# A change to a kernel

A Trainium2 kernel in raw Bass. Each change is traced through the code before it is run; then its result is given, and at the end why.

## The inputs

From the reference program:

~~~python
D_MODEL = 1024
BATCH = 1
SEQ = 128
DEPTH = 2
DEC_BATCH = 1
DEC_SEQ = 256
PAST_LEN = 128
GRID_W = 64
N_MOD = 6
EPS = 1e-6
POOL_WIDTH = 256
POOL_GROUPS = 4
POOL_GROUP_CH = POOL_WIDTH // POOL_GROUPS
POOL_WINDOWS = (2, 4, 8, 16)
SSD_WIDTH = 256
SSD_HEAD_DIM = 64
SSD_HEADS = SSD_WIDTH // SSD_HEAD_DIM
SSD_GROUPS = 2
SSD_STATE = 128
SSD_CONV = 5
SSD_CHUNK = 128
SSD_CONV_CH = SSD_WIDTH + 2 * SSD_GROUPS * SSD_STATE
ATT_HEADS = 4
ATT_HEAD_DIM = 64
ATT_QK = 2 * ATT_HEAD_DIM
ATT_V = 2 * ATT_HEAD_DIM
ATT_WIDTH = ATT_HEADS * ATT_V
Q_BLOCK = 128
ROPE_THETA = 10000.0
MIX_WIDTH = POOL_WIDTH + SSD_WIDTH + ATT_WIDTH
IN_COLS = POOL_WIDTH + SSD_WIDTH + SSD_CONV_CH + 2 * SSD_HEADS + 2 * ATT_HEADS * ATT_QK + ATT_HEADS * ATT_V
PEER_HEADS = 8
PEER_KEYS = 128
PEER_EXPERTS = PEER_KEYS * PEER_KEYS
PEER_TOPK = 16
PEER_QDIM = 256
PEER_HALF = PEER_QDIM // 2
PEER_BLOCK = 128
kernel_name = "hybrid_pool_ssd_diffattn_peer_dit_step"
~~~

The reference program's inputs, by name, type and shape:

~~~text
x_prompt: float32 [1, 128, 1024]
x_sample: float32 [1, 256, 1024]
cache_attn_k: float32 [1, 2, 128, 4, 128]
cache_attn_v: float32 [1, 2, 128, 4, 128]
state_ssd_fwd: float32 [1, 2, 4, 64, 128]
state_ssd_bwd: float32 [1, 2, 4, 64, 128]
c: float32 [1, 1024]
c_ctx: float32 [1024]
mod_w: float32 [2, 1024, 6144]
mod_b: float32 [2, 6144]
norm1_w: float32 [2, 1024]
norm2_w: float32 [2, 1024]
w_in: float32 [2, 1024, 2824]
pool_w: float32 [2, 4, 64, 64]
pool_scale: float32 [2, 256]
ssd_conv_w: float32 [2, 768, 5]
ssd_conv_b: float32 [2, 768]
ssd_A_log: float32 [2, 2, 4]
ssd_dt_bias: float32 [2, 2, 4]
ssd_D: float32 [2, 2, 4]
ssd_norm_w: float32 [2, 256]
attn_lambda: float32 [2, 4, 64]
attn_subln_w: float32 [2, 128]
w_out: float32 [2, 1024, 1024]
peer_wq: float32 [2, 1024, 2048]
peer_keys: float32 [2, 2, 8, 128, 128]
peer_u: float32 [2, 16384, 1024]
peer_v: float32 [2, 16384, 1024]
final_norm_w: float32 [1024]
~~~

## The kernel

This version passes the check below. Parts that the changes do not touch are left out, as marked.

~~~python
from contextlib import ExitStack
import numpy as np
import concourse.bass as bass
from concourse import mybir
ALU = mybir.AluOpType
ACT = mybir.ActivationFunctionType
F32 = mybir.dt.float32
U32 = mybir.dt.uint32
AX_X = mybir.AxisListType.X
P = 128
D = 1024
DB = D // P
# ... lines 13 to 21 left out
PEER_HEADS = 8
# ... lines 23 to 25 left out
CHUNK = 512
# ... lines 27 to 31 left out
QUAD = 32
LAG = 19
GAP = 3
CELLS = ((0, 1, 16), (1, 1, 8), (2, 2, 5), (4, 4, 3), (8, 8, 1))
PACKED = sum(rows * columns for _, rows, columns in CELLS)
# ... lines 37 to 40 left out
W_SLOTS = 2
W_PLACES = 3
MOD_ORDER = (2, 3, 0, 1, 4, 5, 8, 9, 6, 7, 10, 11)
# ... lines 44 to 50 stand in the diff
W_IN = {"pz": (0, 512), "xb0": (512, 512), "xb1": (1024, 264), "q": (1288, 512), "k": (1800, 512), "v": (2312, 512)}
def shape_constants():
    j, i = np.arange(P)[:, None], np.arange(P)[None, :]
    parts = {
# ... lines 55 to 60 left out
        "rows_of": ((np.arange(46)[None, :] - 22 == j % QUAD) & (j % QUAD < 2)).astype(np.float32),
# ... lines 62 to 71 left out
    lam_init = [0.8 - 0.6 * float(np.exp(-0.3 * layer)) for layer in range(DEPTH)]
# ... lines 73 to 86 left out
    return where, np.concatenate(list(parts.values()), 1).astype(np.float32), lat, ctx
# ... lines 88 to 94 left out
    def after(self, name, *key):
        if not self.known:
            return self.sems[name], 1
        return self.sems[name], self.known[name, *key]
EVENTS = """indexed consts_in x_in cond_in cond_ready par_in par_ready bias_in
norms_in mod_whole cache_in init_in band_in keys_in newk newv states_out fw_in y_out
ss h1 rope conv_sum conv dt_abs dt_exp dt_sum dt_ln dta nacs decays rep E M xw enter yo_done silu_z y_n
par_lam lam mx aw o_n h2 x_mid topk_diff topk_exp picked act_done gelu vw acc_free x_new y_ready
pool_step act_step v_step sums o_done h_kept""".split()
def build_pass(nc, io, where, known):
    jobs, events = known or ({}, {})
    stack = ExitStack()
    with stack:
# ... lines 108 to 114 left out
        row_landed = [stack.enter_context(nc.semaphore(f"row_landed{n}")) for n in range(RING + W_SLOTS * DB * CHUNK // D + 33)]
# ... lines 116 to 118 left out
        mark, after = M.mark, M.after
# ... lines 120 to 125 left out
        wring = [sb(f"wring{n}", DB * CHUNK) for n in range(W_SLOTS)]
# ... lines 127 to 129 left out
        mod_rows = sb("mod_rows", CHUNK)
# ... lines 131 to 143 left out
        def c(name, a=0, n=None):
            at, size = where[name]
            return const[:, at + a:at + (size if n is None else a + n)]
# ... lines 147 to 149 left out
        def region(at, n):
            return work[:, at:at + n]
        class Layout:
            pass
# ... lines 154 to 191 left out
        def context_layout(early):
# ... lines 193 to 209 left out
            L.scores = region(12824 if early else 1024, 2048)
# ... lines 211 to 216 left out
            L.best_v = region(9264, 128)
            L.best_p = region(9392, 128).bitcast(U32)
            L.half_p = region(9520, 128).bitcast(U32)
# ... lines 220 to 226 stand in the diff
        mx = [small[:, 24 + 2 * a:26 + 2 * a] for a in range(2)]
        sums = [small[:, 28 + 2 * a:30 + 2 * a] for a in range(2)]
        e_sum = small[:, 32:40]
# ... lines 230 to 247 left out
        def of_layer(layer):
            return slice(QUAD * layer, QUAD * layer + 24)
        def dots_at(k, t):
            return (sum(st.T for st in steps[:k]) + t) % 2 * PICKS
        vw_places = [held[:, :] for held in vw] + [region(16384 + i * CHUNK, CHUNK) for i in range(2)]
# ... lines 253 to 262 left out
        def bank(*key):
            return psum[number(key) % BANKS]
# ... lines 265 to 269 left out
        def take(*key):
            took.append(key)
            return sems["psum_taken", number(key) % BANKS], 1
        def taken(*key):
            return sems["psum_taken", number(key) % BANKS], number(key) // BANKS + 1
        class Step:
            def __init__(self, k):
                self.k, self.layer, self.s = k, k // 2, 1 - k % 2
                self.first = k % 2 == 0
# ... lines 279 to 283 left out
                self.early = k == 1
                self.L = layouts[k]
        steps = [Step(k) for k in range(STEPS)]
# ... lines 287 to 306 stand in the diff
        for n in range(len(chunks)):
            free = range(W_PLACES if n < chunk_no["wq", 0, 3] else W_SLOTS)
            i = min(free, key=lambda i: w_last.get(i, -1))
# ... lines 310 to 313 left out
        def chunk_line(*key):
            return w_places[w_place[chunk_no[key]]][:, 0:DB * W_IN.get(key[0], (0, CHUNK))[1]]
# ... lines 316 to 332 left out
        def spare(views, first, last):
            extra.append((range(len(slots), len(slots) + len(views)), first, last))
# ... lines 335 to 339 left out
        spare([wring[i][:, j * D:(j + 1) * D] for i in range(W_SLOTS) for j in range(DB * CHUNK // D)],
# ... lines 341 to 343 left out
        for n in range(len(stream)):
            free = list(range(RING)) + [i for which, first, last in extra if first <= n < last for i in which]
# ... lines 346 to 350 left out
        left_by = {after_step[STEPS - 3]: ("picked", STEPS - 3, 1),
                   after_step[STEPS - 2]: ("picked", STEPS - 2, 0),
                   after_step[STEPS - 1]: ("picked", STEPS - 1, 1)}
# ... lines 354 to 363 left out
        def _(sp):
            def load(dst, src, name, *key):
                sp.dma_start(dst, src).then_inc(*mark(name, *key, n=16))
            def load_chunk(*key):
                n = chunk_no[key]
                if w_before[n] is not None:
                    sp.wait_ge(*full(*chunks[w_before[n]][1]))
                kind = key[0]
                if kind == "mod":
                    src, at, width = io["mod_w"][key[1]], key[2] * CHUNK, CHUNK
                elif kind in ("wo", "wq"):
                    src, at, width = io["w_out" if kind == "wo" else "peer_wq"][key[1] // 2], key[2] * CHUNK, CHUNK
                else:
                    src, (at, width) = io["w_in"][key[1] // 2], W_IN[kind]
                sp.dma_start(chunk_line(*key), src[:, DB * at:DB * (at + width)]).then_inc(w_landed[w_place[n]], 16)
            def load_params(layer):
                if layer:
                    last = steps[2 * layer - 1]
                    sp.wait_ge(*taken("pm", last.k, 1))
                    sp.wait_ge(*taken("oT", last.k, last.T - 1))
                load(par[:, 0:456], io["params"][layer], "par_in", layer)
            def modulation(layer, order):
                for j in order:
                    load_chunk("mod", layer, j)
# ... lines 388 to 390 left out
            load_chunk("mod", 0, MOD_ORDER[0])
            load_chunk("mod", 0, MOD_ORDER[1])
            for n in range(2):
                load(mod_norm[n][0:56, :], io["mod_norms"][n], "norms_in")
            load(x[2][:, :], io["x_prompt"][0], "x_in", 2)
# ... lines 396 to 402 stand in the diff
                        load_chunk("v", k)
                        for t in range(2):
                            load(x[t][:, :], io["x_sample"][0, t * P:(t + 1) * P, :], "x_in", t)
                    load_params(layer)
                    if k:
                        sp.wait_ge(*after("picked", k - 1, steps[k - 1].T - 1))
                    load(st.L.band, io["band_ctx"], "band_in", k)
                elif not st.early:
                    load_chunk("q", k)
                    load_chunk("k", k)
                if k:
                    load_chunk("v", k)
                load_chunk("xb1", k)
                load_chunk("xb0", k)
                if not st.lat:
                    sp.wait_ge(*taken("k", k, 0))
                    sp.dma_start(io["new_k"][0, layer].rearrange("n h d -> n (h d)"), st.L.qk[0][:, 512:1024])\
                      .then_inc(*mark("newk", layer, n=16))
                load_chunk("pz", k)
                if st.lat:
                    sp.wait_ge(*after("picked", k - 1, steps[k - 1].T - 1))
# ... lines 424 to 429 left out
                    sp.wait_ge(*full("pz", k, st.T - 1))
                    load(st.L.band, io["band_lat"], "band_in", k)
                else:
# ... lines 433 to 439 stand in the diff
                    load_chunk("wq", k, 0)
                if not st.lat:
                    sp.wait_ge(*taken("st", k))
# ... lines 443 to 448 left out
                for cc in range(4):
                    if k or cc:
                        load_chunk("wq", k, cc)
# ... lines 452 to 459 stand in the diff
                else:
                    sp.wait_ge(*after("act_done", st.k, 0, PICKS // LOT - 1))
                final_w = mod_a if st.lat else hn[st.X]
# ... lines 463 to 472 left out
        def _(pool):
            for n, (kind, k, t, r) in enumerate(stream):
# ... lines 475 to 477 left out
                if kind == "v" and r == 0:
                    pool.wait_ge(*after("picked", k, t))
# ... lines 480 to 490 left out
        def _(pe):
            mm, tr = nc.tensor.matmul, nc.tensor.transpose
            def modulation(layer, order):
                if layer == 0 and order[0] == MOD_ORDER[0]:
                    pe.wait_ge(*after("consts_in"))
                    pe.wait_ge(*after("cond_ready"))
                for j in order:
                    p = job(pe, "mod", layer, j)
                    pe.wait_ge(*chunk_landed("mod", layer, j))
                    w = chunk("mod", layer, j)
                    for b in range(DB):
                        g = b % 4 * QUAD
                        ins = mm(p[g:g + QUAD, :], cond3[:, b, :], w[:, b, :], start=(b < 4), stop=(b >= 4))
                    ins.then_inc(*made("mod", layer, j))
                    for done in rows_at(j):
                        add_groups(layer, done)
                    yield ("mod", j)
# ... lines 508 to 514 stand in the diff
                    p = job(pe, name, st.k, vec, half)
                    at = QUAD * st.layer + 2 * (2 * vec + half) + st.s
                    mm(p[:, :], ident[of_layer(st.layer), at:at + 1].broadcast_to([24, P]), mod_rows[of_layer(st.layer), :],
                       start=True, stop=True).then_inc(*made(name, st.k, vec, half))
            def widen_first(st):
                pe.wait_ge(*after("mod_whole", st.layer, 0))
                widen(st, 1, "mod_a")
                widen(st, 0, "mod_b")
            def widen_second(st):
                pe.wait_ge(*after("mod_whole", st.layer, 1))
                widen(st, 2, "mod_g1")
# ... lines 526 to 533 stand in the diff
                for t in range(st.T) if only is None else (only,):
                    pe.wait_ge(*after(("h1", "h2")[which], st.k, t))
                    for half in range(2):
# ... lines 537 to 541 left out
            def project(st, name, n, slot=0, key=None):
# ... lines 543 to 546 left out
                for t in range(st.T):
                    jk = (name, k, t)
                    p = job(pe, *jk)
                    for b in range(DB):
                        ins = mm(p[:, 0:n], st.L.hT[0][:, b, t * P:(t + 1) * P], w[:, b, slot:slot + n],
                                 start=(b == 0), stop=(b == DB - 1))
                    ins.then_inc(*made(*jk))
            def conv_project(st, blocks, key):
                pe.wait_ge(*chunk_landed(*key))
                w = chunk(*key)
                for i, bb in enumerate(blocks):
                    p = job(pe, "xb", st.k, bb)
                    for b in range(DB):
                        ins = mm(p[:, 0:st.N], w[:, b, i * P:(i + 1) * P], st.L.hT[0][:, b, 0:st.N],
                                 start=(b == 0), stop=(b == DB - 1))
                    ins.then_inc(*made("xb", st.k, bb))
            def opening(st):
# ... lines 564 to 568 left out
                pe.wait_ge(*taken("hT1", k, T - 1, 1))
                project(st, "q", CHUNK)
                yield ("in", 0)
                project(st, "k", CHUNK)
                yield ("in", 1)
            def dense(st):
                k, T, N = st.k, st.T, st.N
                project(st, "v", CHUNK)
# ... lines 577 to 584 left out
                project(st, "pz", CHUNK)
# ... lines 586 to 588 left out
                for t in range(T):
                    o = 24 * t
                    mm(p[:, o:o + 4], tri[0], dta[:, 8 * t:8 * t + 4], start=True, stop=True)
                    mm(p[:, o + 4:o + 8], tri[1], dta[:, 8 * t + 4:8 * t + 8], start=True, stop=True)
                    ins = mm(p[:, o + 8:o + 16], ones, dta[:, 8 * t:8 * t + 8], start=True, stop=True)
                ins.then_inc(*made("cum", k))
                for t in range(T):
                    if st.lat:
                        pe.wait_ge(*after("rope", k, t))
                    else:
                        pe.wait_ge(*taken("k", k, t))
# ... lines 600 to 607 left out
                pe.wait_ge(*taken("pz", k, T - 1))
# ... lines 609 to 616 left out
                for pair in range(2):
                    p = job(pe, "pm", k, pair)
                    pe.wait_ge(*taken("pl", k, pair))
# ... lines 620 to 642 left out
                for t in range(T):
# ... lines 644 to 658 left out
                    if st.lat:
                        p = job(pe, "yo", k, t)
                        pe.wait_ge(*after("init_in", st.layer))
                        pe.wait_ge(*taken("st", k))
                        for d in range(2):
                            state = st.L.enter0 if d == t else st.L.enter1
                            for g in range(2):
                                o = d * 256 + g * P
                                ins = mm(p[:, o:o + P], st.L.conv[:, 4 + g, t * P:(t + 1) * P], state[:, o:o + P],
# ... lines 668 to 671 left out
                    for h in range(4):
                        ins = mm(p[:, h * 64:(h + 1) * 64], st.L.mixed[:, h * P:(h + 1) * P], st.L.nat[t][:, h * 64:(h + 1) * 64],
# ... lines 674 to 676 left out
                modulate_at(st, "scanned")
# ... lines 678 to 685 left out
                def scores_of(t, h):
                    for m in range(2):
                        p = job(pe, "s", k, t, h, m)
                        mm(p[:, 0:st.NK], st.L.qT[64 * m:64 * m + 64, h, t * P:(t + 1) * P], st.L.kT[64 * m:64 * m + 64, h, 0:st.NK],
# ... lines 690 to 694 left out
                for i, (t, h) in enumerate(heads):
# ... lines 696 to 702 left out
                    pe.wait_ge(*taken("wT", k, t, h))
                    for kt in range(st.NK // P):
                        v = st.L.v_nat[kt] if kt < T else st.L.v_cached
                        ins = mm(p[:, 0:P], st.L.wT[i % 2][:, kt * P:(kt + 1) * P], v[:, h * P:(h + 1) * P],
# ... lines 707 to 710 left out
                    if t == 0 and h < ATT_HEADS - 1:
                        modulate_at(st, ("head", h))
# ... lines 713 to 721 left out
                pe.wait_ge(*taken("oT", k, T - 1))
                for t in range(T):
                    for cc in range(2):
                        pe.wait_ge(*chunk_landed("wo", k, cc))
                        p = job(pe, "wo", k, t, cc)
                        for b in range(DB):
                            ins = mm(p[:, :], st.L.catT[:, b, t * P:(t + 1) * P], chunk("wo", k, cc)[:, b, :],
# ... lines 729 to 732 left out
                pe.wait_ge(*taken("hT2", k, T - 1, 1))
                for b in range(16):
# ... lines 735 to 737 left out
                    for kb in range(DB):
                        ins = mm(p[:, 0:N], chunk("wq", k, b // 4)[:, kb, (b % 4) * P:(b % 4 + 1) * P], st.L.hT[1][:, kb, 0:N],
                                 start=(kb == 0), stop=(kb == DB - 1))
                    ins.then_inc(*made("pq", k, b))
                    if b % 4 == 3:
# ... lines 743 to 749 stand in the diff
                            b = 4 * i + j
                            key = (b % 2) * PEER_HEADS + b // 2
# ... lines 752 to 763 stand in the diff
                    widen(steps[k], 5, "mod_g2")
                if kind != "v":
                    return
# ... lines 767 to 773 left out
                for _, landed, count in four:
                    pe.wait_ge(landed, count)
                for half in range(2):
                    for j in range(4):
                        at = (r + j) % SHARE * QUAD
                        ins = mm(acc[half][QUAD * j:QUAD * (j + 1), :], w[:, at:at + QUAD],
                                 four[j][0][:, half * CHUNK:(half + 1) * CHUNK], start=(r == 0), stop=(r + 4 == PICKS))
                        if half:
                            ins.then_inc(v_used, 1)
            run_beside(steps, plans, lambda layer: modulation(layer, MOD_ORDER[:4]), opening, dense, gather)
        @block.scalar
        def _(act):
            A = nc.scalar.activation
            def take_rows(layer, j):
# ... lines 788 to 797 stand in the diff
                    ins = A(dst[:, half * CHUNK:(half + 1) * CHUNK], bank(name, st.k, vec, half)[:, :], ACT.Copy)
                    ins.then_inc(*take(name, st.k, vec, half))
            def widen_first(st):
# ... lines 801 to 810 left out
                widen(st, 3, "mod_b", mod_b)
            def modulation(layer):
                for j in MOD_ORDER[:4]:
# ... lines 814 to 822 stand in the diff
            def square(st, which, only=None):
                for t in range(st.T) if only is None else (only,):
                    if which == 0:
# ... lines 826 to 833 left out
                    A(hn[st.X + t][:, :], x[st.X + t][:, :], ACT.Square, accum_out=ss[:, t:t + 1])\
                        .then_inc(*mark("ss", st.k, which, t))
            def turn_h(st, which, only=None):
                name = ("hT1", "hT2")[which]
                for t in range(st.T) if only is None else (only,):
                    for half in range(2):
                        carry(st.L.hT[which][:, 4 * half:4 * half + 4, t * P:(t + 1) * P],
                              bank(name, st.k, t, half)[:, :].rearrange("p (b n) -> p b n", b=4), name, st.k, t, half)
            def opening(st):
# ... lines 843 to 850 left out
                for name, where_to in (("q", 0), ("k", 512)):
                    for t in range(T):
                        carry(st.L.qk[t][:, where_to:where_to + 512], bank(name, k, t)[:, :], name, k, t)
                    yield ("in", where_to // 512)
            def dense(st):
                k, T, N = st.k, st.T, st.N
                for t in range(T):
                    carry(st.L.v_nat[t], bank("v", k, t)[:, :], "v", k, t)
                yield ("in", 2)
                yield "rope"
                for t in range(T):
                    carry(dtraw[:, 8 * t:8 * t + 8], bank("dt", k, t)[:, 0:8], "dt", k, t)
                for b in (4, 5):
                    carry(st.L.xraw[:, b, 2:2 + N], bank("xb", k, b)[:, 0:N], "xb", k, b)
                yield ("in", 3)
                for b in range(4):
                    carry(st.L.xraw[:, b, 2:2 + N], bank("xb", k, b)[:, 0:N], "xb", k, b)
                yield ("in", 4)
                if st.first:
                    act.wait_ge(*after("par_in", st.layer))
                    A(a_log, a_log, ACT.Exp).then_inc(*mark("par_ready", st.layer))
                    act.wait_ge(*after("par_lam", st.layer))
                    A(dot2[:, 0:2], dot2[:, 0:2], ACT.Exp).then_inc(*mark("lam", st.layer))
                act.wait_ge(*after("dt_abs", k))
                A(dt_u[:, 0:8 * T], dt_u[:, 0:8 * T], ACT.Exp, scale=-1.0).then_inc(*mark("dt_exp", k))
                act.wait_ge(*after("dt_sum", k))
                A(dt_u[:, 32:32 + 8 * T], dt_u[:, 16:16 + 8 * T], ACT.Ln).then_inc(*mark("dt_ln", k))
                yield "dt"
                for t in range(T):
                    carry(st.L.pz[t], bank("pz", k, t)[:, :], "pz", k, t)
                yield ("in", 5)
                act.wait_ge(*after("nacs", k))
                A(cumsum[:, 0:24 * T], cumsum[:, 0:24 * T], ACT.Exp).then_inc(*mark("decays", k))
                for t in range(T):
                    for side, dst in enumerate((st.L.qT, st.L.kT)):
                        carry(dst[:, :, t * P:(t + 1) * P],
                              bank("qkT", k, t, side)[:, :].rearrange("p (h n) -> p h n", h=4), "qkT", k, t, side)
                yield "conv"
                for pair in range(2):
                    carry(st.L.pooledT[:, pair, 0:N], bank("pl", k, pair)[:, 0:N], "pl", k, pair)
                if not st.lat:
                    act.wait_ge(*after("newk", st.layer))
                for pair in range(2):
                    carry(st.L.catT[:, pair, 0:N], bank("pm", k, pair)[:, 0:N], "pm", k, pair, scale=pool_s[:, pair:pair + 1])
                modulate_at(st, "summed")
                act.wait_ge(*after("conv_sum", k))
                A(st.L.conv[:, :, 0:N], st.L.conv[:, :, 0:N], ACT.Silu).then_inc(*mark("conv", k))
                for t in range(T):
                    A(st.L.pz[t][:, 256:512], st.L.pz[t][:, 256:512], ACT.Silu).then_inc(*mark("silu_z", k, t))
                for t in range(T):
                    carry(st.L.nat[t], bank("xbn", k, t)[:, :], "xbn", k, t)
                yield "xw"
                if not st.lat:
                    carry(st.L.enter0, bank("st", k)[:, :], "st", k)
                modulate_at(st, "states")
                for t in range(T):
                    yield ("decay", t)
                    for d in range(2):
# ... lines 909 to 911 left out
                        for h in range(4):
                            o = (4 * d + h) * P
                            ins = A(st.L.decay[:, o:o + P], bank("seg", k, t, d)[:, h * P:(h + 1) * P], ACT.Exp,
                                    bias=dt_end[:, 8 * t + 4 * d + h:8 * t + 4 * d + h + 1])
                        ins.then_inc(*take("seg", k, t, d))
                    yield ("seg", t)
                modulate_at(st, "scanned")
                for t in range(T):
                    for b in range(2):
                        act.wait_ge(*full("yT", k, t))
                        ins = A(st.L.catT[:, 2 + b, t * P:(t + 1) * P], bank("yT", k, t)[:, b * P:(b + 1) * P], ACT.Copy,
                                scale=y_w[:, b:b + 1])
                    ins.then_inc(*take("yT", k, t))
                yield "y"
                heads = [(t, h) for t in range(T) for h in range(ATT_HEADS)]
                def exps(i):
                    t, h = heads[i]
                    act.wait_ge(*after("mx", k, t, h))
                    for m in range(2):
                        A(st.L.prob[i % 2][m][:, 0:st.NK], bank("s", k, t, h, m)[:, 0:st.NK], ACT.Exp,
                          bias=mx[i % 2][:, m:m + 1], scale=ATT_SCALE,
                          accum_out=sums[i % 2][:, m:m + 1]).then_inc(*take("s", k, t, h, m))
                exps(0)
                for i, (t, h) in enumerate(heads):
# ... lines 936 to 938 left out
                    carry(st.L.wT[i % 2][:, 0:st.NK], bank("wT", k, t, h)[:, 0:st.NK], "wT", k, t, h)
                    if h == 0 and t:
                        act.wait_ge(*full("oT", k, t - 1))
                    carry(st.L.o_nat[:, h * P:(h + 1) * P], bank("o", k, t, h)[:, 0:P], "o", k, t, h)
                    if t == 0 and h < ATT_HEADS - 1:
                        modulate_at(st, ("head", h))
                    if i == len(heads) - 1:
                        widen_second(st)
                    if h == ATT_HEADS - 1:
                        act.wait_ge(*full("oT", k, t))
                        A(st.L.catT[:, 4:8, t * P:(t + 1) * P], bank("oT", k, t)[:, :].rearrange("p (b n) -> p b n", b=4),
                          ACT.Copy, scale=subln_s).then_inc(*take("oT", k, t))
# ... lines 951 to 957 left out
                for b in range(16):
                    carry(st.L.pqT[:, b, 0:N], bank("pq", k, b)[:, 0:N], "pq", k, b)
                    if b % 4 == 3:
                        yield ("wq", b // 4)
                for t in range(T):
                    for i in range(4):
                        if t and i == 0:
# ... lines 965 to 976 stand in the diff
                        act.wait_ge(*after("x_new", k - 1, steps[k - 1].T - 1))
                    widen(steps[k], 5, "mod_g2", mod_g2)
                if kind != "g":
# ... lines 980 to 982 left out
                A(dots[:, at:at + LOT], dots[:, at:at + LOT], ACT.Gelu_apprx_tanh).then_inc(*mark("gelu", k, t, i))
            act.wait_ge(*after("cond_in"))
            A(cond[:, :], cond[:, :], ACT.Silu).then_inc(*mark("cond_ready"))
            run_beside(steps, plans, modulation, opening, dense, gather)
        @block.vector
        def _(dve):
# ... lines 989 to 995 left out
            def inverse_rms(out, sq, n):
# ... lines 997 to 1005 left out
                for _ in range(3):
# ... lines 1007 to 1018 left out
            def take_rows(layer, j):
                lane = of_layer(layer)
                for done in rows_at(j):
                    if layer == 0 and done == MOD_ORDER[0]:
                        dve.wait_ge(*after("bias_in"))
                    dve.wait_ge(*full("modr", layer, done))
                    V.tensor_tensor(mod_rows[lane, :], mod_rows[lane, :], bank("modr", layer, done)[lane, :], ALU.add)\
                        .then_inc(*take("modr", layer, done))
                    dve.wait_ge(*taken("modr", layer, done))
                    for n in range(2):
                        if done == MOD_LAST[n]:
                            dve.wait_ge(*after("norms_in"))
                            V.scalar_tensor_tensor(mod_rows[lane, :], mod_rows[lane, :], c("scales", n, 1)[lane, :],
                                                   mod_norm[n][lane, :], ALU.add, ALU.mult).then_inc(*mark("mod_whole", layer, n))
                            dve.wait_ge(*after("mod_whole", layer, n))
            def modulation(layer):
                for j in MOD_ORDER[:4]:
# ... lines 1036 to 1044 stand in the diff
                    dve.wait_ge(*after("ss", st.k, which, t))
                    inverse_rms(rstd[:, t:t + 1], ss[:, t:t + 1], D)
                    h = hn[st.X + t][:, :]
                    dve.wait_ge(*taken("mod_a", st.k, 4 if which else 1, 1))
                    d(V.scalar_tensor_tensor(h, x[st.X + t][:, :], rstd[:, t:t + 1], mod_a[:, :], ALU.mult, ALU.mult))
                    settle()
                    dve.wait_ge(*taken("mod_b", st.k, 3 if which else 0, 1))
                    V.tensor_tensor(h, h, mod_b[:, :], ALU.add).then_inc(*mark(name, st.k, t))
            def rounds(values, n, width, top, index, t, at):
                for r in range(2):
                    for b in range(n):
                        d(V.max(top[:, b * TOPK + 8 * r:b * TOPK + 8 * r + 8], values[:, b * width:(b + 1) * width]))
                    settle()
                    for b in range(n):
                        d(V.max_index(index[:, b * TOPK + 8 * r:b * TOPK + 8 * r + 8],
                                      top[:, b * TOPK + 8 * r:b * TOPK + 8 * r + 8], values[:, b * width:(b + 1) * width]))
                    settle()
                    if r == 0:
                        for b in range(n):
                            d(V.match_replace(values[:, b * width:(b + 1) * width], top[:, b * TOPK:b * TOPK + 8],
                                              values[:, b * width:(b + 1) * width], LOWEST))
                        settle()
                    yield ("choose", t, at + r)
# ... lines 1068 to 1071 left out
            def choose(st, t):
                k = st.k
                for i in range(4):
                    dve.wait_ge(*taken("ps", k, t, i))
                yield from rounds(st.L.scores, 2 * PEER_HEADS, P, st.L.top_v, st.L.top_i, t, 0)
# ... lines 1077 to 1080 left out
                cd, first = st.L.cand.rearrange("p (h n) -> p h n", h=PEER_HEADS), 0
                for row, n, m in CELLS:
                    wide = [P, PEER_HEADS, n, m]
                    d(V.tensor_tensor(cd[:, :, first:first + n * m].rearrange("p h (a b) -> p h a b", b=m),
                                      tv[:, :, 0, row:row + n].unsqueeze(3).broadcast_to(wide),
                                      tv[:, :, 1, 0:m].unsqueeze(2).broadcast_to(wide), ALU.add))
                    first += n * m
                settle()
                yield from rounds(st.L.cand, PEER_HEADS, PACKED, st.L.best_v, st.L.best_p, t, 2)
# ... lines 1090 to 1092 left out
                first = 0
                for row, n, m in CELLS:
                    starts = [first + m * i for i in range(1, n + (row + n < TOPK))]
                    first += n * m
# ... lines 1097 to 1151 left out
                V.tensor_tensor(gates[:, at:at + PICKS].rearrange("p (h k) -> p h k", h=PEER_HEADS), bv,
                                e_sum.unsqueeze(2).broadcast_to([P, PEER_HEADS, TOPK]), ALU.mult)\
                    .then_inc(*mark("picked", k, t))
                dve.wait_ge(*after("picked", k, t))
# ... lines 1156 to 1162 left out
            def dense(st):
                k, T, N = st.k, st.T, st.N
                yield ("in", 2)
                if st.lat:
                    for t in range(T):
                        dve.wait_ge(*taken("q", k, t))
                        dve.wait_ge(*taken("k", k, t))
# ... lines 1170 to 1205 left out
                dve.wait_ge(*taken("dt", k, T - 1))
# ... lines 1207 to 1233 left out
                for b in range(CONV_BLOCKS):
                    dve.wait_ge(*taken("xb", k, b))
# ... lines 1236 to 1252 left out
                V.tensor_copy(cs[:, :, 0:16], cp[:, :, 0:16]).then_inc(*take("cum", k))
                dve.wait_ge(*taken("cum", k))
# ... lines 1255 to 1261 left out
                for s in range(2):
                    t = s if st.lat else 0
                    dve.wait_ge(*taken("xbn", k, t))
# ... lines 1265 to 1268 left out
                if st.lat:
# ... lines 1270 to 1276 left out
                    V.tensor_tensor(st.L.enter1, st.L.enter1, bank("st", k)[:, :], ALU.add).then_inc(*take("st", k))
                    dve.wait_ge(*taken("st", k))
                yield "xw"
                modulate_at(st, "states")
                for t in range(T):
# ... lines 1282 to 1286 left out
                    for s in range(2):
                        dve.wait_ge(*taken("seg", k, t, s))
# ... lines 1289 to 1300 left out
                    V.memset(dot2[:, 2:3], 0.0).then_inc(*take("cb", k, t))
# ... lines 1302 to 1306 left out
                    if st.lat:
                        dve.wait_ge(*full("yo", k, t))
                        V.tensor_tensor(st.L.decay[:, 0:512].rearrange("p (h n) -> p h n", h=8),
                                        bank("yo", k, t)[:, :].rearrange("p (h n) -> p h n", h=8),
                                        cs[:, t, 0:8].unsqueeze(2).broadcast_to([P, 8, 64]), ALU.mult)\
                            .then_inc(*take("yo", k, t))
                        dve.wait_ge(*taken("yo", k, t))
# ... lines 1314 to 1318 left out
                    V.tensor_tensor(st.L.y_nat[t], st.L.y_nat[t], bank("y", k, t)[:, 0:256], ALU.add).then_inc(*take("y", k, t))
                    dve.wait_ge(*taken("y", k, t))
# ... lines 1321 to 1328 left out
                modulate_at(st, "scanned")
                yield "y"
                heads = [(t, h) for t in range(T) for h in range(ATT_HEADS)]
                def row_max(i):
                    t, h = heads[i]
                    for m in range(2):
                        dve.wait_ge(*full("s", k, t, h, m))
                        d(V.reduce_max(mx[i % 2][:, m:m + 1], bank("s", k, t, h, m)[:, 0:st.NK], AX_X))
# ... lines 1337 to 1340 left out
                for i, (t, h) in enumerate(heads):
                    yield ("head", i)
                    for m in range(2):
                        dve.wait_ge(*taken("s", k, t, h, m))
# ... lines 1345 to 1354 left out
                    if t == 0 and h < ATT_HEADS - 1:
                        modulate_at(st, ("head", h))
                    if h == ATT_HEADS - 1:
                        dve.wait_ge(*taken("o", k, t, h))
# ... lines 1359 to 1367 left out
                dve.wait_ge(*taken("mod_g1", k, 2, 1))
                for t in range(T):
                    for cc in range(2):
                        tmp = st.L.mixed if cc == 0 else st.L.xw
                        g = mod_g1[:, cc * CHUNK:(cc + 1) * CHUNK]
                        xt = x[st.X + t][:, cc * CHUNK:(cc + 1) * CHUNK]
                        dve.wait_ge(*full("wo", k, t, cc))
                        V.tensor_tensor(tmp, bank("wo", k, t, cc)[:, :], g, ALU.mult).then_inc(*take("wo", k, t, cc))
                        dve.wait_ge(*taken("wo", k, t, cc))
# ... lines 1377 to 1382 left out
                for i in range(4):
                    yield ("wq", i)
                yield ("ps", 0)
# ... lines 1386 to 1393 stand in the diff
                    dve.wait_ge(v_used, used_after["v", k, t, (q - deep + 1) * SHARE - 1])
                elif k == STEPS - 1 and t:
                    dve.wait_ge(v_used, used_after["v", k, t - 1, PICKS - (deep - 1 - q) * SHARE - 1])
# ... lines 1397 to 1403 left out
            def gather(kind, k, t, i):
# ... lines 1405 to 1431 left out
                elif kind == "v":
                    pass
                else:
                    dve.wait_ge(v_used, used_after["v", k, t, PICKS - 1])
                    dve.wait_ge(*taken("mod_g2", k, 5, 1))
                    for a in range(2):
                        d(V.tensor_tensor(acc[a][:, :], acc[a][:, :], mod_g2[:, a * CHUNK:(a + 1) * CHUNK], ALU.mult))
                    settle()
                    for a in range(2):
                        xt = x[n][:, a * CHUNK:(a + 1) * CHUNK]
# ... lines 1442 to 1447 left out
                    if st.layer == DEPTH - 1:
                        for a in range(2):
                            xt = x[n][:, a * CHUNK:(a + 1) * CHUNK]
# ... lines 1451 to 1461 left out
            run_beside(steps, plans, modulation, opening, dense, gather)
    assert sorted(map(str, took)) == sorted(map(str, numbers)), "each psum job is taken once"
    return numbers, M.reached
def previous_tile(steps, k, t):
    if t:
        return k, t - 1
    return k - 1, steps[k - 1].T - 1
# ... lines 1469 to 1476 stand in the diff
    names += [(("in", 2), 7 * T), ("rope", 0)]
    names += [(("in", i), w * T) for i, w in ((3, 4.5), (4, 7))]
    names += [("dt", 4), (("in", 5), 7 * T), ("conv", 7), ("xw", 9)]
# ... lines 1480 to 1486 left out
    for t in range(T):
        names += [(("ps", t), 6)]
        names += [(("choose", t, i), w) for i, w in enumerate((15, 10, 9, 5, 8, 3, 5, 10))]
        names += [(("exp", t), 2)]
    return names
BESIDE_LATENT = {
# ... lines 1493 to 1497 left out
    ("wq", 3): "u31 v13", ("ps", 0): "g1 v14", ("choose", 0, 0): "w1 s4 s5 v15", ("choose", 0, 1): "v16",
    ("choose", 0, 2): "v17 v18", ("choose", 0, 3): "v19", ("choose", 0, 4): "v20", ("choose", 0, 5): "v21",
    ("choose", 0, 6): "s6 v22", ("choose", 0, 7): "v23", ("ps", 1): "v24", ("choose", 1, 0): "s7 v25 v26",
    ("choose", 1, 1): "v27", ("choose", 1, 2): "v28", ("choose", 1, 4): "v29", ("choose", 1, 5): "v30",
    ("choose", 1, 6): "v31", ("exp", 1): "x0"}
BESIDE_OPENING = {"h": "u0 u1", ("in", 0): "u2 u3 u4", ("in", 1): "u5", ("in", 2): "u6 u7", ("in", 3): "u8 u9", ("in", 4): "u10"}
def beside_latent(st, early):
    texts = dict(BESIDE_LATENT) if early else BESIDE_LATENT | BESIDE_OPENING | {"dt": "u11"}
    return {name: [(word[0], st.k, 0, int(word[1:])) for word in text.split()] for name, text in texts.items()}
def events_two(st):
# ... lines 1508 to 1511 left out
    for t in range(st.T):
        first = t * per
        behind = first + LAG + t * GAP
        for i in range(per):
            put(first + i, 0, "u", st.k, t, i)
            put(behind + i, 4, "v", st.k, t, i)
        for c in range(PICKS // LOT):
            put(first + (c + 1) * lots - 1, 1, "g", st.k, t, c)
            put(first + (c + 1) * lots, 2, "w", st.k, t, c)
        for q in range(PICKS // SHARE):
            put(behind + q * SHARE // UNIT - 2, 3, "s", st.k, t, q)
        put(behind + per + 1, 5, "x", st.k, t, 0)
    return [event for slot in sorted(at) for _, event in sorted(at[slot], key=lambda e: e[0])]
ROOM = 0.8
EARLY = 8
def spread(plan, names, events):
    whole, so_far, done = sum(w for _, w in names), 0.0, 0
# ... lines 1529 to 1534 left out
def gather_plans(steps):
    plans, left = [], []
    for k in range(len(steps) + 1):
        names = pauses_of(steps[k]) if k < len(steps) else []
        labels = [name for name, _ in names]
        plan = {}
        def part(first, last):
            return names[labels.index(first):labels.index(last) + 1]
        if k and k < len(steps) and steps[k].T == 2:
            beside = beside_latent(steps[k - 1], steps[k].early)
            plan = {name: beside.get(name, []) for name in labels}
            left = events_two(steps[k])
            spread(plan, part(("ps", 1), ("exp", 1)), left[:EARLY])
# ... lines 1548 to 1559 left out
    return plans
BEFORE = {("wq", 1): ("start",), ("wq", 2): ("h",), ("ps", 0): (("in", 0), ("in", 1))}
def run_beside(steps, plans, modulation, opening, dense, gather):
# ... lines 1563 to 1572 stand in the diff
            yield name
            for expected in BEFORE.get(name, ()) if ahead else ():
                assert next(ahead) == expected
        if ahead:
            assert next(ahead, None) is None
    for k, plan in enumerate(plans):
# ... lines 1579 to 1581 left out
        if k < len(steps):
# ... lines 1583 to 1586 left out
            assert seen == [n for n, _ in pauses_of(steps[k])], seen
# ... lines 1588 to 1596 left out
def laid_out(inputs):
    arrays = {name: inputs[name] for name in PLAIN}
    for name, widths in (("w_in", [width for _, width in W_IN.values()]), ("mod_w", [CHUNK] * 12),
                         ("w_out", [CHUNK] * 2), ("peer_wq", [CHUNK] * 4)):
        arrays[name] = by_chunks(inputs[name], widths)
    mod_bias = np.zeros((56, CHUNK), np.float32)
    mod_norms = np.ones((2, 56, CHUNK), np.float32)
    for layer in range(DEPTH):
        for s in range(2):
            first = QUAD * layer + s
            mod_bias[first:first + 24:2] = inputs["mod_b"][layer].reshape(12, CHUNK)
            for n, name in enumerate(("norm1_w", "norm2_w")):
                for half, j in enumerate(MOD_SCALES[2 * n:2 * n + 2]):
                    mod_norms[n, first + 2 * j] = inputs[name][layer, half * CHUNK:(half + 1) * CHUNK]
# ... lines 1611 to 1644 left out
def kernel(**inputs):
    import concourse.bacc as bacc
    from concourse.bass_utils import run_bass_kernel_spmd
# ... lines 1648 to 1651 left out
    for _ in range(2):
# ... lines 1653 to 1656 left out
~~~

## The check

Each version is built for the chip and then run in the instruction-level simulator with its race detector on. The run must end, and the outputs must be finite and agree with the reference within bounds. A version can fail by a data race, a semaphore race, a deadlock, NaN or inf, wrong values, a read of memory that it has not written, or a refusal by the build. The simulator fills memory that was never written with NaN and refuses most reads of bytes that still belong to an earlier tile.

## Change 1, to the kernel above

~~~diff
--- before.py
+++ after.py
@@ -44,7 +44,9 @@
 MOD_SCALES = (2, 3, 8, 9)
 MOD_FIRST, MOD_LAST = (2, 4, 10), (1, 7, 11)
 MOD_AT = {"summed": (4,), "states": (5,), "scanned": (8,), ("head", 0): (9,), ("head", 1): (6,), ("head", 2): (7,),
-          "late": (10, 11)}
+          }
+MOD_BESIDE = dict(zip((("ps", 0), *(("choose", 0, i) for i in range(5)), *(("choose", 1, i) for i in range(8))),
+                      [(0, 10), (0, 11)] + [(1, j) for j in MOD_ORDER]))
 def rows_at(j):
     before = [] if j in MOD_FIRST else [MOD_ORDER[MOD_ORDER.index(j) - 1]]
     return before + ([j] if j in MOD_LAST else [])
@@ -220,7 +222,9 @@
             L.half_f = [region(9648, 128), region(3072, 128)]
             return L
         layouts = [latent_layout() if k % 2 else context_layout(k == 0) for k in range(STEPS)]
-        mod_part = region(17456, CHUNK)
+        mod_parts = {True: region(17456, CHUNK), False: region(8216, CHUNK)}
+        def mod_part(layer, j):
+            return mod_parts[(layer, j) not in MOD_BESIDE.values()]
         dtraw = small[:, 0:16]
         ss = small[:, 16:20]
         rstd = small[:, 20:24]
@@ -287,20 +291,20 @@
         chunks = []
         for st in steps:
             k, last = st.k, st.T - 1
-            if st.first:
-                chunks += [(("mod", st.layer, j), ("mod", st.layer, j)) for j in MOD_ORDER[:4]]
+            if k == 0:
+                chunks += [(("mod", 0, j), ("mod", 0, j)) for j in MOD_ORDER[:4]]
             if not st.early:
                 chunks += [(("q", k), ("q", k, last)), (("k", k), ("k", k, last))]
             chunks += [(("v", k), ("v", k, last)),
                        (("xb1", k), ("xb", k, 5)), (("xb0", k), ("xb", k, 3)), (("pz", k), ("pz", k, last))]
-            if st.first:
-                chunks += [(("mod", st.layer, j), ("mod", st.layer, j)) for j in MOD_ORDER[4:10]]
+            if k == 0:
+                chunks += [(("mod", 0, j), ("mod", 0, j)) for j in MOD_ORDER[4:10]]
             chunks += [(("wo", k, cc), ("wo", k, last, cc)) for cc in range(2)]
             chunks += [(("wq", k, cc), ("pq", k, 4 * cc + 3)) for cc in range(4)]
             if k + 1 < STEPS and steps[k + 1].early:
                 chunks += [((name, k + 1), (name, k + 1, steps[k + 1].T - 1)) for name in "qk"]
-            if st.first:
-                chunks += [(("mod", st.layer, j), ("mod", st.layer, j)) for j in MOD_ORDER[10:]]
+            if k == 1:
+                chunks += [(("mod", *which), ("mod", *which)) for which in MOD_BESIDE.values()]
         chunk_no = {key: n for n, (key, _) in enumerate(chunks)}
         w_places = [held[:, :] for held in wring] + [region(10288, DB * CHUNK)]
         w_place, w_before, w_filled, w_last = [], [], [], {}
@@ -396,7 +400,8 @@
             for st in steps:
                 k, layer = st.k, st.layer
                 if st.first:
-                    modulation(layer, MOD_ORDER[2 if k == 0 else 0:4])
+                    if k == 0:
+                        modulation(0, MOD_ORDER[2:4])
                     load_chunk("q", k)
                     load_chunk("k", k)
                     if k == 0:
@@ -433,7 +438,8 @@
                     sp.wait_ge(*taken("v", k, 0))
                     sp.dma_start(io["new_v"][0, layer].rearrange("n h d -> n (h d)"), st.L.v_nat[0])\
                       .then_inc(*mark("newv", layer, n=16))
-                    modulation(layer, MOD_ORDER[4:10])
+                    if k == 0:
+                        modulation(0, MOD_ORDER[4:10])
                 load_chunk("wo", k, 0)
                 load_chunk("wo", k, 1)
                 if k == 0:
@@ -452,8 +458,9 @@
                 if k + 1 < STEPS and steps[k + 1].early:
                     load_chunk("q", k + 1)
                     load_chunk("k", k + 1)
-                if st.first:
-                    modulation(layer, MOD_ORDER[10:])
+                if k == 1:
+                    for which in MOD_BESIDE.values():
+                        load_chunk("mod", *which)
             for st in steps[-2:]:
                 if st.lat:
                     sp.wait_ge(*after("h2", st.k, st.T - 1))
@@ -508,7 +515,7 @@
             def add_groups(layer, j):
                 p = job(pe, "modr", layer, j)
                 pe.wait_ge(*taken("mod", layer, j))
-                mm(p[of_layer(layer), :], c("rows_of", 22 - 2 * j, 24), mod_part, start=True, stop=True)\
+                mm(p[of_layer(layer), :], c("rows_of", 22 - 2 * j, 24), mod_part(layer, j), start=True, stop=True)\
                     .then_inc(*made("modr", layer, j))
             def widen(st, vec, name):
                 for half in range(2):
@@ -526,8 +533,13 @@
                 widen(st, 4, "mod_a")
                 widen(st, 3, "mod_b")
             def modulate_at(st, point):
-                if st.first:
-                    for _ in modulation(st.layer, MOD_AT[point]):
+                if st.k == 0:
+                    for _ in modulation(0, MOD_AT[point]):
+                        pass
+            def modulate_beside(st, point):
+                if st.k == 1 and point in MOD_BESIDE:
+                    layer, j = MOD_BESIDE[point]
+                    for _ in modulation(layer, (j,)):
                         pass
             def turn_h(st, which, only=None):
                 name = ("hT1", "hT2")[which]
@@ -743,7 +755,7 @@
                         yield ("wq", b // 4)
                 pe.wait_ge(*taken("pq", k, 15))
                 pe.wait_ge(*after("keys_in", k))
-                for t in range(T):
+                def key_scores(t):
                     for i in range(4):
                         p = job(pe, "ps", k, t, i)
                         for j in range(4):
@@ -752,12 +764,18 @@
                             ins = mm(p[:, j * P:(j + 1) * P], st.L.pqT[:, b, t * P:(t + 1) * P], st.L.keysT[:, key * P:(key + 1) * P],
                                      start=True, stop=True)
                         ins.then_inc(*made("ps", k, t, i))
+                key_scores(0)
+                if T == 2 and not st.early:
+                    key_scores(1)
                 for t in range(T):
                     yield ("ps", t)
+                    modulate_beside(st, ("ps", t))
                     for i in range(8):
                         yield ("choose", t, i)
+                        modulate_beside(st, ("choose", t, i))
+                        if st.early and (t, i) == (0, 4):
+                            key_scores(1)
                     yield ("exp", t)
-                modulate_at(st, "late")
             def gather(kind, k, t, i):
                 if kind == "s" and t == 0 and i == PICKS // SHARE - 1:
                     pe.wait_ge(*taken("modr", steps[k].layer, MOD_ORDER[-1]))
@@ -788,10 +806,8 @@
                 n = MOD_ORDER.index(j)
                 if n or layer:
                     act.wait_ge(*full("modr", *((layer, MOD_ORDER[n - 1]) if n else (layer - 1, MOD_ORDER[-1]))))
-                if layer and not n:
-                    act.wait_ge(*after("picked", 2 * layer - 1, steps[2 * layer - 1].T - 1))
                 act.wait_ge(*full("mod", layer, j))
-                A(mod_part, bank("mod", layer, j)[:, :], ACT.Copy).then_inc(*take("mod", layer, j))
+                A(mod_part(layer, j), bank("mod", layer, j)[:, :], ACT.Copy).then_inc(*take("mod", layer, j))
             def widen(st, vec, name, dst):
                 for half in range(2):
                     act.wait_ge(*full(name, st.k, vec, half))
@@ -814,9 +830,12 @@
                     take_rows(layer, j)
                     yield ("mod", j)
             def modulate_at(st, point):
-                if st.first:
+                if st.k == 0:
                     for j in MOD_AT[point]:
-                        take_rows(st.layer, j)
+                        take_rows(0, j)
+            def modulate_beside(st, point):
+                if st.k == 1 and point in MOD_BESIDE:
+                    take_rows(*MOD_BESIDE[point])
             def carry(dst, src, *key, scale=1.0):
                 act.wait_ge(*full(*key))
                 A(dst, src, ACT.Copy, scale=scale).then_inc(*take(*key))
@@ -965,12 +984,13 @@
                             act.wait_ge(*after("picked", k, t - 1))
                         carry(st.L.scores[:, i * 512:(i + 1) * 512], bank("ps", k, t, i)[:, :], "ps", k, t, i)
                     yield ("ps", t)
+                    modulate_beside(st, ("ps", t))
                     for i in range(8):
                         yield ("choose", t, i)
+                        modulate_beside(st, ("choose", t, i))
                     act.wait_ge(*after("topk_diff", k, t))
                     A(st.L.best_v, st.L.best_v, ACT.Exp).then_inc(*mark("topk_exp", k, t))
                     yield ("exp", t)
-                modulate_at(st, "late")
             def gather(kind, k, t, i):
                 if kind == "s" and t == 0 and i == PICKS // SHARE - 1:
                     if k:
@@ -1036,9 +1056,15 @@
                     take_rows(layer, j)
                     yield ("mod", j)
             def modulate_at(st, point):
-                if st.first:
+                if st.k == 0:
                     for j in MOD_AT[point]:
-                        take_rows(st.layer, j)
+                        take_rows(0, j)
+            points = [("ps", 0), *(("choose", 0, i) for i in range(8)), *(("choose", 1, i) for i in range(8)), ("exp", 1)]
+            def modulate_beside(st, point):
+                if st.k == 1 and point in points[1:]:
+                    behind = points[points.index(point) - 1]
+                    if behind in MOD_BESIDE:
+                        take_rows(*MOD_BESIDE[behind])
             def modulate(st, which, only=None):
                 name = ("h1", "h2")[which]
                 for t in range(st.T) if only is None else (only,):
@@ -1386,8 +1412,9 @@
                 for t in range(T):
                     if t:
                         yield ("ps", t)
-                    yield from choose(st, t)
-                modulate_at(st, "late")
+                    for name in choose(st, t):
+                        yield name
+                        modulate_beside(st, name)
             def share(k, t, q):
                 deep = 4 if k == STEPS - 1 else 2
                 if q >= deep:
@@ -1469,8 +1496,6 @@
 def pauses_of(st):
     T = st.T
     names = []
-    if st.first and st.k:
-        names += [(("mod", j), 8) for j in MOD_ORDER[:4]]
     if not st.early:
         names += [("start", 0), ("h", 5 * T)]
         names += [(("in", i), w * T) for i, w in enumerate((10, 7))]
@@ -1563,10 +1588,9 @@
     def work(st):
         following = steps[st.k + 1] if st.k + 1 < len(steps) else None
         ahead = opening(following) if following and following.early else None
-        if st.first:
-            for name in modulation(st.layer):
-                if st.k:
-                    yield name
+        if st.k == 0:
+            for _ in modulation(0):
+                pass
         if not st.early:
             yield from opening(st)
         for name in dense(st):
~~~

### Trace

1. The diff, hunk by hunk.
- `MOD_AT` loses `"late"`. `MOD_BESIDE` maps 1+5+8 = 14 pauses to 2+12 = 14 pairs (layer, j).
- `mod_part` becomes two regions: 17456..17967 as before, and 8216..8727 for the 14 pairs.
- `chunks` and the SP loads move those 14 to the end of step 1.
- PE: `add_groups` reads `mod_part(layer, j)`. `modulate_at` runs in step 0 only, and `modulate_beside` is new. `key_scores(1)` of the early step moves behind ("choose", 0, 4).
- ACT: the wait on `picked` goes, the destination changes, and `take_rows` follows the pauses.
- DVE: `take_rows` comes one pause later than on ACT.
- `pauses_of` and `work` lose the layer-1 opening.

2. Are SP issue order and `chunks` the same? Step 0 has mod 2,3,0,1; q,k; v,xb1,xb0,pz; six mods; wo; wq; then q,k of step 1. SP does the same, two mods being loaded before its loop. Step 1 has v,xb1,xb0,pz,wo,wq, then the 14. `if k == 1: for which in MOD_BESIDE.values(): load_chunk("mod", *which)` stands in the same place and iterates the same dict. Step 2 then begins at q in both. The orders agree.

3. Can SP hang on the 14 loads? They come after `wq` chunk 3, when only `W_SLOTS` = 2 places remain. The first loads wait for `pq` jobs, and later ones for `full("mod", ...)` two chunks back. PE reaches each of those in pause order and needs only chunks already issued. What follows on SP is step 2's material, which the printed step 1 code does not ask for.

4. Which groups are added at which pause? `rows_at(10)` is [], `rows_at(11)` is [10, 11], `rows_at(2)` is [], `rows_at(3)` is [2], `rows_at(0)` is [3], `rows_at(1)` is [0, 1], `rows_at(4)` is [], and so on to `rows_at(11)` again. On PE, ("ps",0) makes mod(0,10). ("choose",0,0) makes mod(0,11), modr(0,10), modr(0,11). ("choose",0,1) makes mod(1,2). ("choose",0,4) makes mod(1,1), modr(1,0), modr(1,1). ("choose",1,7) makes mod(1,11), modr(1,10), modr(1,11). Every job occurs once.

5. Does DVE take each modr once? `points` runs ps0, choose 0,0..7, choose 1,0..7, exp 1. At choose(0,0), behind is ps0, giving `take_rows(0, 10)` with no rows. At choose(0,1) it takes modr(0,10) and (0,11). At choose(0,5) it takes (1,0) and (1,1). At choose(1,0), behind is choose(0,7), not in `MOD_BESIDE`. At exp(1) it takes (1,10) and (1,11), provided that `choose` yields ("exp", t). That yield is in omitted lines, but the assertion `seen == [n for n, _ in pauses_of(steps[k])]` needs every name, and the printed DVE loop has no other place for exp. ("ps",1) and ("exp",0) are not in `points` and do nothing.

6. Is `mod_part` overwritten before its reader is done? ACT copies mod(1,2) only after `full("modr", 0, 11)`, and any other j after the modr of its predecessor. For (0,10) the predecessor is modr(0,7). PE waits `taken("mod", layer, j)` before reading. For mod(0,11), PE makes the mod job, then modr(0,10) from the old contents; ACT waits for that, copies, and PE makes modr(0,11). This handshake is complete in both regions.

7. Can the PSUM banks deadlock? `BANKS` is omitted; `acc` holds two of the eight banks and `h_kept` two more, so take 4. Number the step-1 jobs from b: ps(t=0) b..b+3, mod10 b+4, mod11 b+5, modr10 b+6, modr11 b+7, mod2 b+8, mod3 b+9, modr2 b+10, mod0 b+11, modr3 b+12, mod1 b+13, modr0 b+14, modr1 b+15, ps(t=1) b+16..b+19. Job b+14 needs b+10, taken by DVE at choose(0,4). Job b+16 needs b+12, taken by DVE at choose(0,4), and b+19 needs b+15, which DVE takes at choose(0,5). The t=1 scores hold four banks until `picked(1,0)`. The next jobs are the two widenings of step 0's mod_g2, on the banks of b+16 and b+17, which ACT frees after `picked(1,0)`. Nothing waits in a ring here.

8. The tail, with a = mod6: modr9 a+1, mod7 a+2, modr6 a+3, modr7 a+4, mod10 a+5, mod11 a+6, modr10 a+7, modr11 a+8. ACT at choose(1,7) waits for modr(1,10), which needs a+3 taken by DVE at choose(1,6). ACT issues `topk_exp` only afterwards. Could DVE wait for `topk_exp` before its choose(1,6) pause? That wait is omitted. ACT's exponential already stood behind all eight choose yields, so nothing printed puts the DVE wait so early. Not shown as a hang.

9. Is mod_g2 of step 0 still right? Its widening comes with "s7" at ("choose",1,0). PE there waits `taken("modr", steps[k].layer, MOD_ORDER[-1])`, i.e. (0,11), which DVE takes at choose(0,1), earlier. Step 2 waits on `mod_whole` of layer 1, marked in step 1.

10. Do layer-1 rows disturb layer 0? `of_layer(1)` is partitions 32..55 and `of_layer(0)` is 0..23; modr writes and widening reads stay in their own lane. Operands are legal: ACT copies fp32 PSUM to SBUF, and PE reads SBUF. DVE adds with one PSUM input, as the Trainium skill's PSUM page allows.

11. Does delaying `key_scores(1)` expose pqT or keysT? Before, those reads were ordered with nothing at the start of DVE's t=0 choosing either, since DVE waits there only for its own tile's ps jobs. A buffer shared with its writes before choose(0,0) would have raced already; for its later writes this shows nothing. ACT still writes t=1 scores after `picked(1,0)`. The new writer in that window is mod_part at 8216.

12. What else owns 8216..8727? `latent_layout` is omitted, as are the 33 other spare gather rows. The removed `picked` wait protected 17456, and layer 1 no longer writes it. A step-2 writer released by `picked(1,1)` could precede modr(1,11): the band load or a spare row. The printed context buffers (1024..3071 scores, 3072..3199, 9264 upwards) miss the range; the band's address is not printed. This stays open without evidence of an overlap.

13. Weighing. Job counts, chunk order, handshakes and bank reuse close. The riskiest access is the ACT copy into 8216..8727 during step 1's choosing; its own reuse is closed by `act.wait_ge(*full("modr", ...))`, while its neighbours are unseen. The expectation is a pass, with a race over that region, then a hang around `topk_exp`, as the remaining risks.

Verdict before the run: it passes the check (chance of passing: 73 in 100).

### Result

The version failed with a data race.

~~~text
RaceCondition: Single-core race (core 0)
READ(mod_rows) without proper synchronization with prior op WRITE(mod_rows) which is DVE instruction #1279, but this READ is only synchronized with DVE instructions through #1278.
Prior Instruction I-14220 : DVE TensorScalarPtr wait:S[norms_in]>=32 out=[dt.float32@mod_rows_set+16384:[[512, 24], [1, 512]]] in=[dt.float32@mod_rows_set+16384:[[512, 24], [1, 512]], dt.float32@const_set+36831:[[1124, 24], [1, 1]], dt.float32@mod_norm1_set+16384:[[512, 24], [1, 512]]] op0=AluOpType.add reverse0=False op1=AluOpType.mult reverse1=False apply_transpose=False is_tensor_scalar_addr=False is_scalar_tensor_tensor=True is_tensor_tensor_scan=False negate_second_output=False  update:S[mod_whole]++1
Current Instruction I-8250 :  PE Matmult wait:S[psum_taken0]>=62 out=[dt.float32@psum0_set:[[512, 128], [1, 512]]] in=[dt.float32@mod_rows_set+16384:[[512, 24], [1, 512]], dt.float32@const_set+36005:[[1124, 24], [0, 128]]] start_tensor_calc=True stop_tensor_calc=True tile_size=(32, 128) tile_position=(32, 0)  update:S[psum_full0]++1
~~~

## Trying a fix

The message sets PE's layer-1 read of `mod_rows` (16384 = 32 × 512) against DVE #1279, the `mod_norm[1]` product after row 7; PE is ordered only through #1278. Column 36005 − 32 × 1124 = 37 is likely step 2's `widen(st, 1, "mod_a")`, half 0. `widen_first` waits for `mod_whole` (1, 0), marked after row 1, yet its matmul reads all 24 rows. Formerly PE made the later row jobs after this read. `MOD_BESIDE` now makes all twelve in step 1, so DVE's product and adds through (1, 11), the last at `("exp", 1)`, may still be running. The read must follow the last add. Only layer 1 may wait so: in step 0 job (0, 11) comes later, and PE would hang. Waiting in `widen_first` covers every later widening.

~~~diff
--- before.py
+++ after.py
@@ -526,4 +526,6 @@
             def widen_first(st):
                 pe.wait_ge(*after("mod_whole", st.layer, 0))
+                if st.layer:
+                    pe.wait_ge(*taken("modr", st.layer, MOD_ORDER[-1]))
                 widen(st, 1, "mod_a")
                 widen(st, 0, "mod_b")
~~~

The take of `modr` (1, 11) is on DVE's last write to the layer's rows, behind the product #1279, so the new wait orders all of them before the read. PE has made that job by `("choose", 1, 7)`, and DVE takes it at `("exp", 1)` without needing step 2 from PE, so no cycle is seen. No buffer or job is added. The unseen neighbours of 8216..8727 in step 2 remain the main risk; a pass is likelier. Chance of passing: 77 in 100.

The patched version passed the check.

The run confirms that the missing order was PE's layer-1 read against DVE's row writes, and that no second fault lay behind it in the simulator; the patched version was not run on a chip. The patch cures the fault and keeps the change. It gives up PE's start on those widenings before DVE's last add. The claims that DVE takes (1, 11) at `("exp", 1)` and needs nothing of step 2, and that `widen_first` runs before the other layer-1 widenings, rest partly on left-out lines.

## Why change 1 failed

A read is safe only if every write to any of its bytes, here 24 rows although one is picked out, is ordered before it or after it. Before the change the early mark sufficed: DVE's later writes needed `full("modr", ...)` of jobs that PE made after the read, and the Trainium skill says MATMULs complete in program order.

The Trainium skill calls unsynchronised concurrent access a real hazard. Here `mod_norms[1]` is one on the selected rows and the slice of `rows_of` gives zero for the rows of any other `j`, so they are likely rewritten with equal values; `"scales"` is not printed. Harm on a chip is unclear and not run.

The trace in hindsight. Step 9 stopped short at "Step 2 waits on `mod_whole` of layer 1, marked in step 1." The sentence is true, but the step took a mark made in step 1 for proof that the rows were finished, although step 5 had already listed DVE taking layer 1's last rows as late as exp(1).

Step 10 compared lane 1 only with lane 0, although `mod_rows[lane, :]` is the whole 24-row operand of every add and of every widening matmul. Listing the lane's writers after the mark would have shown it.

Step 7 was also one pause off, without effect on its conclusion: modr2, its job b+10, belongs to `take_rows(1, 3)`, which DVE runs at choose(0,3), not at choose(0,4).

Step 12's open neighbours of 8216 were not the reported fault. Step 13 called the copy into that region the riskiest access and held the handshakes closed, while the one between PE and DVE over `mod_rows` was open. The patched version keeps that region and ran clean in the simulator.

To carry over. When production of a shared buffer moves ahead of a consumer, list every in-place write to the consumer's whole operand, and check that each is ordered before the read or after it; a mark that was enough because later writes stood behind the read no longer is.
